# A change to a kernel

A Trainium2 kernel in raw Bass. Each change is traced through the code before it is run; then its result is given, and at the end why.

## The inputs

From the reference program:

~~~python
D_MODEL = 1024
BATCH = 1
SEQ = 512
DEPTH = 1
DEC_BATCH = 8
DEC_SEQ = 8
PAST_LEN = 4096
PAGE_SIZE = 128
MIX_WIDTH = D_MODEL
SGU_WIDTH = MIX_WIDTH // 2
CONV_WIDTH = MIX_WIDTH - SGU_WIDTH
SGU_HEADS = 4
SGU_HEAD_DIM = SGU_WIDTH // SGU_HEADS
CHUNK = 128
CONV_K = 31
MEM_TOKENS = 256
X_HEADS = 4
X_HEAD_DIM = D_MODEL // X_HEADS
FFN_DIM = 4 * D_MODEL
IN_COLS = 2 * SGU_WIDTH + 2 * CONV_WIDTH
EPS = 1e-6
kernel_name = 'hymba_sgu_conformer_macaron_decoder_step'
_drawn_inputs = setup_inputs
def setup_inputs(seed: int = 0) -> dict:
    key = jax.random.key(seed)
    ks = iter(jax.random.split(key, 48))
    def nrm(shape, scale):
        return jax.random.normal(next(ks), shape, jnp.float32) * scale
    def gain(shape):
        return 1.0 + nrm(shape, 0.02)
    L = DEPTH
    d = D_MODEL
    return {
        'x_prompt': nrm((BATCH, SEQ, d), 1.0),
        'x_sample': nrm((DEC_BATCH, DEC_SEQ, d), 1.0),
        'mem_prompt': nrm((BATCH, MEM_TOKENS, d), 1.0),
        'cache_mem_k': nrm((L, DEC_BATCH, MEM_TOKENS, X_HEADS, X_HEAD_DIM), 1.0),
        'cache_mem_v': nrm((L, DEC_BATCH, MEM_TOKENS, X_HEADS, X_HEAD_DIM), 1.0),
        'state_conv': nrm((L, DEC_BATCH, CONV_K - 1, CONV_WIDTH), 0.5),
        'ffn1_g_pre': gain((L, d)),
        'ffn1_w_gate': nrm((L, d, FFN_DIM), d ** -0.5),
        'ffn1_w_up': nrm((L, d, FFN_DIM), d ** -0.5),
        'ffn1_w_down': nrm((L, FFN_DIM, d), FFN_DIM ** -0.5),
        'ffn1_g_post': gain((L, d)),
        'mix_g_pre': gain((L, d)),
        'mix_w_in': nrm((L, d, IN_COLS), d ** -0.5),
        'sgu_ln_g': gain((L, SGU_WIDTH)),
        'sgu_ln_b': nrm((L, SGU_WIDTH), 0.02),
        'sgu_w_s': nrm((L, SGU_HEADS, CHUNK, CHUNK), CHUNK ** -0.5),
        'sgu_b_s': 1.0 + nrm((L, SGU_HEADS, CHUNK), 0.02),
        'conv_w': nrm((L, CONV_K, CONV_WIDTH), CONV_K ** -0.5),
        'conv_b': nrm((L, CONV_WIDTH), 0.02),
        'conv_ln_g': gain((L, CONV_WIDTH)),
        'conv_ln_b': nrm((L, CONV_WIDTH), 0.02),
        'mix_w_out': nrm((L, MIX_WIDTH, d), MIX_WIDTH ** -0.5),
        'mix_g_post': gain((L, d)),
        'mem_g': gain((L, d)),
        'xattn_g_pre': gain((L, d)),
        'xattn_w_q': nrm((L, d, X_HEADS * X_HEAD_DIM), d ** -0.5),
        'xattn_w_k': nrm((L, d, X_HEADS * X_HEAD_DIM), d ** -0.5),
        'xattn_w_v': nrm((L, d, X_HEADS * X_HEAD_DIM), d ** -0.5),
        'xattn_w_o': nrm((L, X_HEADS * X_HEAD_DIM, d), (X_HEADS * X_HEAD_DIM) ** -0.5),
        'xattn_g_post': gain((L, d)),
        'ffn2_g_pre': gain((L, d)),
        'ffn2_w_gate': nrm((L, d, FFN_DIM), d ** -0.5),
        'ffn2_w_up': nrm((L, d, FFN_DIM), d ** -0.5),
        'ffn2_w_down': nrm((L, FFN_DIM, d), FFN_DIM ** -0.5),
        'ffn2_g_post': gain((L, d)),
    }
def setup_inputs(seed=0):
    import zlib
    import numpy as np
    out = dict(_drawn_inputs(seed))
    spreads = {}
    factors = {'ffn1_g_pre': 3.885,
     'ffn1_g_post': 5.909,
     'sgu_ln_g': 8.091,
     'sgu_ln_b': 8.57,
     'sgu_b_s': 4.702,
     'conv_b': 4.197,
     'conv_ln_g': 7.084,
     'conv_ln_b': 8.0,
     'mix_g_post': 4.064,
     'mem_g': 2.911,
     'xattn_g_pre': 4.992,
     'xattn_g_post': 18.973,
     'ffn2_g_pre': 28.985,
     'ffn2_g_post': 47.087}
    for name, (base, spread) in spreads.items():
        noise = np.random.default_rng([zlib.crc32(name.encode()), seed]).standard_normal(out[name].shape)
        drawn = base * np.exp(spread * noise) if base else spread * noise
        out[name] = __import__('jax').numpy.asarray(drawn.astype(out[name].dtype))
    for name, factor in factors.items():
        out[name] = (out[name] * factor).astype(out[name].dtype)
    return out
~~~

## The kernel

This version passes the check below. Parts that the changes do not touch are left out, as marked.

~~~python
from contextlib import ExitStack
import concourse.bass as bass
from concourse import mybir
F32 = mybir.dt.float32
F32R = mybir.dt.float32r
ACT = mybir.ActivationFunctionType
ALU = mybir.AluOpType
AX_X = mybir.AxisListType.X
ds = bass.ds
PARTS = 2
PDT = F32R
PRODUCTS = [(0, 0), (0, 1), (1, 0)]
P = 128
D = 1024
KT = D // P
FFN = 4096
SEQ = 512
NB = 8
DEC = 8
T = SEQ + NB * DEC
HALF = T // 2
FOLD = T // 4
BLOCKS = FFN // D
MEM = 256
MT = MEM // P
HEADS = 4
SGW = 512
CW = 512
CT = CW // P
TAPS = 31
LEFT = TAPS - 1
GLU_S = LEFT + SEQ
GLU_W = GLU_S + NB * (LEFT + DEC)
EPS = 1e-6
TT = 5
JOBS_PER_BLOCK = 3 * KT
SLABS_PER_BLOCK = JOBS_PER_BLOCK // 2
GROUPS = 8
KH = KT // 2
RAW = 2
P1, P5, P6, P2, P7, P4, P3 = range(7)
def token_tile(i):
    return i * P, (P if i < 4 else NB * DEC)
class Plan:
# ... lines 45 to 48 left out
        self.base = {}
    def job_run(self, name, count):
        self.base[name] = (self.jobs, self.n)
        self.jobs += count
        self.n += count
# ... lines 54 to 57 left out
def make_plan():
    pl = Plan()
# ... lines 60 to 70 left out
    pl.job_run("k2", 2)
    pl.job_run("sv2", 1)
    pl.use("vt1")
    pl.job_run("sv3", 1)
    pl.use("vt2")
    pl.job_run("u0", 1)
    pl.use("vt3")
    pl.job_run("u1", 1)
# ... lines 79 to 87 stand in the diff
    pl.job_run("q", 8)
    for i in range(4):
        pl.use(f"sc{i}")
        for b in (2 * i, 2 * i + 1):
# ... lines 92 to 102 left out
def build(nc, a, out):
    pl = make_plan()
# ... lines 105 to 113 left out
    with ctx:
# ... lines 115 to 131 left out
        def sem(name):
            return ctx.enter_context(nc.semaphore(name))
# ... lines 134 to 137 left out
        convw = sb("convw", [P, CT, TAPS + 1])
# ... lines 139 to 148 left out
        bst, bag = small[:, 40:70], small[:, 70:80]
        vrs, rc = small[:, 80:85], small[:, 85:90]
        h = sb("h", [P, KT, T])
        raw = sb("raw", [P, RAW, KT, 256])
# ... lines 153 to 161 stand in the diff
                   [("pT_", [P, 8, SEQ], F32), ("vx", [P, 2, MT, D], F32)],
                   [("vT", [P, KT, MEM], F32), ("ktok", [P, MT, D], F32)],
                   [("a0", [P, above], F32), ("xin", [P, TT, D], F32)],
                   [("a1", [P, above], F32), ("sv", [P, TT, SGW], F32), ("glu", [P, CT, GLU_W], F32)],
                   [("a2", [P, above], F32), ("memraw", [P, MT, D], F32)],
                   [("a3", [P, above], F32), ("kring", [P, 3, MT, D], F32)],
# ... lines 168 to 183 stand in the diff
        slots = [ctx.enter_context(nc.psum_tensor(f"slot{i}", [P, 2, 512], F32)) for i in range(4)]
        HI0 = {"ffn1": 0, "mix": KT * BLOCKS, "att": KT * BLOCKS + 8, "ffn2": KT * BLOCKS + 8 + KT + 1}
        MID0 = {"ffn1": 0, "mix": KT * BLOCKS, "ffn2": KT * BLOCKS + 8}
        GATE0 = {"ffn1": 0, "glu0": 2, "glu1": 4, "ffn2": 6}
# ... lines 188 to 193 left out
        t1, t2, k1, k2 = slice(0, HALF), slice(HALF, T), slice(KH, KT), slice(0, KH)
# ... lines 195 to 200 left out
        convb, clg, clb = ([gvec[:, CV0 + 4 * i + t:CV0 + 4 * i + t + 1] for t in range(CT)] for i in range(3))
        slot_free = [sem(f"slot_free{i}") for i in range(4)]
        job_done = sem("job_done")
        filled = sem("filled")
        loaded = [sem(f"loaded{i}") for i in range(RAW)]
        whi, wlo = sem("whi"), sem("wlo")
        ld_small, ld_cw, ld_ws, ld_bs, ld_ln, ld_st = (sem(f"ld_{x}") for x in ("small", "cw", "ws", "bs", "ln", "st"))
        ld_rest = sem("ld_rest")
        ld_mem, ld_xs, ld_bd = sem("ld_mem"), sem("ld_xs"), sem("ld_bd")
        ld_x = [sem(f"ld_x{i}") for i in range(4)]
        ld_k = [sem(f"ld_k{i}") for i in range(4)]
        ld_v = [sem(f"ld_v{i}") for i in range(5)]
        id_set, const_set, masked, bd_zero, glu_zero, eps_set = (
            sem(x) for x in ("id_set", "const_set", "masked", "bd_zero", "glu_zero", "eps_set"))
        mem_sq, mem_rt, mem_rs, mem_n = (sem(x) for x in ("mem_sq", "mem_rt", "mem_rs", "mem_n"))
        gate_out, gate_scaled, k_stored, v_stored = (sem(x) for x in ("gate_out", "gate_scaled", "k_stored", "v_stored"))
        normed, turned_b, b_hi, b_lo = sem("normed"), sem("turned_b"), sem("b_hi"), sem("b_lo")
        a11_hi, q13_hi, q2_hi, a2_hi, q4_hi = (sem(x) for x in ("a11_hi", "q13_hi", "q2_hi", "a2_hi", "q4_hi"))
        a11_lo, q13_lo, q2_lo, a2_lo, q4_lo = (sem(x) for x in ("a11_lo", "q13_lo", "q2_lo", "a2_lo", "q4_lo"))
        q13_sum, q2_sum, q4_sum = (sem(x) for x in ("q13_sum", "q2_sum", "q4_sum"))
        p1_done, p5_done, p6_done, p2_done, p7_done, p4_done = (sem(f"p{i}_done") for i in (1, 5, 6, 2, 7, 4))
        p1_copied, p6_copied, p7_copied, c22_done = (sem(x) for x in ("p1_copied", "p6_copied", "p7_copied", "c22_done"))
        c21_silu, c11_silu, c22_silu = (sem(x) for x in ("c21_silu", "c11_silu", "c22_silu"))
        c21_mul, c11_mul, c22_mul = (sem(x) for x in ("c21_mul", "c11_mul", "c22_mul"))
        gated, mid_hi, mid_ready = sem("gated"), sem("mid_hi"), sem("mid_ready")
        sums = {}
        for s, parts in (("pre", ("squared", "recip", "added", "summed", "hi", "ready")),
                         ("post", ("squared", "recip", "added", "scaled", "done"))):
            made = {x: sem(f"{s}_{x}") for x in parts}
            for i in range(1, 5):
                sums[f"{s}{i}"] = made
        sums["cmean"] = {"summed": sem("cmean_summed")}
        sums["cvar"] = {x: sem(f"cvar_{x}") for x in ("squared", "recip", "summed")}
        NORMS = ("pre1", "post1", "pre2", "cvar", "post2", "pre3", "post3", "pre4", "post4")
        rooted, spread = sem("rooted"), sem("spread")
        PER_NORM = {"squared": KT, "recip": 1, "summed": 3, "hi": KT, "ready": KT, "scaled": KT, "done": KT}
        def normed_to(s, x, count):
            if s[0] != "p":
                return sums[s][x], count
            each = (4 if s.startswith("pre") else KT - 2) if x == "added" else PER_NORM[x]
            return sums[s][x], (int(s[-1]) - 1) * each + count
# ... lines 242 to 247 stand in the diff
            sem(x) for x in ("qs_zero", "qs_ready", "ps_zero", "s_exp", "os_ready"))
        vs_used, gs_ready = sem("vs_used"), sem("gs_ready")
        stored, y_stored = sem("stored"), sem("y_stored")
        y_turned, y_out_a, y_out_v = (sem(x) for x in ("y_turned", "y_out_a", "y_out_v"))
# ... lines 252 to 272 left out
        def wait_use_freed(eng, u):
            eng.wait_ge(slot_free[u % 4], u // 4 + 1)
        def wait_freed(eng, name):
            wait_use_freed(eng, pl.aux[name][1])
# ... lines 277 to 280 left out
        VECTORS = ([(8 * k, 8, a[name].rearrange("l (t p) -> (l t) p", p=P)) for k, name in enumerate(GAINS)]
                   + [(CV0 + 4 * k, 4, a[name].rearrange("l (t p) -> (l t) p", p=P))
                      for k, name in enumerate(("conv_b", "conv_ln_g", "conv_ln_b"))])
# ... lines 284 to 287 left out
                   + [("xattn_w_v", c * 256) for c in range(4)]
                   + [("mix_w_out", c * 256) for c in range(4)]
                   + [("xattn_w_q", c * 256) for c in range(4)] + [("xattn_w_o", c * 256) for c in range(4)])
# ... lines 291 to 297 stand in the diff
        WINOGRAD = [pl.base[name][0] + b * JOBS_PER_BLOCK + i for name in ("ffn1", "ffn2") for b in range(BLOCKS)
                    for i in range(0 if b else GROUPS, 2 * GROUPS)]
        def prepared(J):
            return J - sum(j < J for j in KV) - sum(j < J for j in WINOGRAD)
# ... lines 302 to 313 left out
        def group_use(name, g):
            return pl.base[name][1] + 2 * g
        def group_count(name, g, b):
# ... lines 317 to 322 stand in the diff
            return raw[:, s % RAW, k2, 0:P]
        def a2_of(s):
            return raw[:, s % RAW, k2, :].rearrange("p k (c n) -> p c k n", c=2)
        def a21_twice(s):
            return raw[:, s % RAW, k1, P:2 * P].unsqueeze(1).to_broadcast([P, 2, KH, P])
# ... lines 328 to 331 left out
        def _(sp):
# ... lines 333 to 379 left out
            sp.dma_start(xin[0:NB * DEC, 4], x_s).then_inc(ld_xs, 16)
# ... lines 381 to 395 left out
            sp.dma_start(y_sample.rearrange("b s d -> (b s) d"), ytok[0:NB * DEC, 4]).then_inc(y_stored, 16)
# ... lines 397 to 401 left out
        def _(pool):
# ... lines 403 to 420 left out
            for b in range(NB):
                o = slice(b * DEC, (b + 1) * DEC)
                pool.dma_start(bd[o, :, o], wsT[0:DEC, :, 0:DEC]).then_inc(ld_bd, 16)
            def ffn(name):
                def add_weights(g, b):
# ... lines 426 to 428 left out
                    nc.gpsimd.tensor_tensor(a11_of(s), a11_of(s), q13[:, 0], ALU.add).then_inc(q2_sum, 1)
                    pool.wait_ge(q2_lo, group_count(name, g, b))
                    nc.gpsimd.tensor_tensor(a11_of(s), a12_of(s), a11_of(s), ALU.add).then_inc(q4_sum, 1)
# ... lines 432 to 438 left out
            nc.gpsimd.memset(glu[:, :, 0:LEFT], 0.0).then_inc(glu_zero, 1)
            pool.wait_ge(job_done, pl.base["glu0"][0])
            pool.dma_start(straw[:, :, :], a["state_conv"].rearrange("l (g b) k c -> (b k) (l g) c", g=2)).then_inc(ld_st, 16)
            pool.dma_start(lng[:, :], a["sgu_ln_g"].partition_broadcast(P).rearrange("p l c -> p (l c)")).then_inc(ld_ln, 16)
            pool.dma_start(lnb[:, :], a["sgu_ln_b"].partition_broadcast(P).rearrange("p l c -> p (l c)")).then_inc(ld_ln, 16)
            pool.dma_start(cs_s[0, :, 0:LEFT - DEC, :], a["state_conv"][0, :, DEC:LEFT, :]).then_inc(stored, 16)
            pool.wait_ge(ld_ln, 32)
            for i in range(TT):
                m = token_tile(i)[1]
                pool.wait_ge(sv_n, i + 1)
                nc.gpsimd.tensor_tensor(sv[0:m, i], sv[0:m, i], lng[0:m, :], ALU.mult).then_inc(sv_g, 1)
                pool.wait_ge(sv_g, i + 1)
                nc.gpsimd.tensor_tensor(sv[0:m, i], sv[0:m, i], lnb[0:m, :], ALU.add).then_inc(sv_b, 1)
            pool.wait_ge(sv_b, TT)
            pool.dma_start(cv_p[0, 0, :, :], sv[:, 3]).then_inc(stored, 16)
            pool.dma_start(cv_s.rearrange("l b s c -> (l b s) c"), sv[0:NB * DEC, 4]).then_inc(stored, 16)
            for name, dst, rows, done in (("ktok", mem_k_o, ktok, k_stored), ("vtok", mem_v_o, vtok, v_stored)):
                for t in range(MT):
                    wait_freed(pool, f"{name}{t}")
                pool.dma_start(dst.rearrange("l b (t p) h d -> p (l b t) (h d)", p=P), rows[:, :, :]).then_inc(done, 16)
# ... lines 459 to 461 left out
            pool.dma_start(cs_s[0, :, LEFT - DEC:LEFT, :], osm[0:NB * DEC, :]).then_inc(stored, 16)
            pool.wait_ge(stored, 16 * 5)
            for b in range(NB):
# ... lines 465 to 470 left out
                dst = kring[:, b % 4] if b % 4 < 3 else k3[:, :, :]
                pool.dma_start(dst, ck[b].rearrange("(t p) d -> p t d", p=P)).then_inc(ld_k[b % 4], 16)
                if b == 3:
                    nc.gpsimd.memset(qs[:, :, :, :], 0.0).then_inc(qs_zero, 1)
            for b in range(NB):
# ... lines 476 to 483 left out
                dst = vx[:, b - 3] if 3 <= b < 5 else kring[:, b % 5]
                pool.dma_start(dst, cv[b].rearrange("(t p) d -> p t d", p=P)).then_inc(ld_v[b % 5], 16)
            ffn("ffn2")
        @block.scalar
        def _(act):
            def prepare(J, b=0, products=None):
# ... lines 490 to 497 left out
                elif J >= 2:
                    act.wait_ge(job_done, two_before(J) + 1 + b * JOBS_PER_BLOCK)
                nc.scalar.activation(wp[:, J % 2, 0], raw[:, s % RAW, :, (J % 2) * P:(J % 2 + 1) * P], ACT.Copy)\
                    .then_inc(whi, 1)
            def copy_job(name, i, dst, cols=None):
# ... lines 503 to 509 stand in the diff
                free(nc.scalar.activation(dst if cols else halves(dst), src, ACT.Copy), u)
            def square(name, t, src):
                if t >= 2:
# ... lines 513 to 530 left out
            def pre_norm(post, pre, g, job, kind="plain", dst=n):
                for t in range(KT):
                    if post:
                        act.wait_ge(*normed_to(post, "done", t + 1))
                    elif t in (0, 3):
                        prepare(t // 3)
                    nc.scalar.activation(dst[:, 0, t], h[:, t], ACT.Copy, scale=gain[g][t]).then_inc(sums[pre]["hi"], 1)
# ... lines 538 to 549 left out
            def ffn(name, post, beside=None):
                J0, u0 = pl.base[name]
                def b_high(dst, src):
                    nc.scalar.activation(dst, src, ACT.Copy).then_inc(b_hi, 1)
                def high(tile, src):
                    nc.scalar.activation(mid[:, 0, tile], src, ACT.Copy).then_inc(mid_hi, 1)
# ... lines 556 to 583 left out
                def high_a11(g, b):
                    nc.scalar.activation(wu[:, P1, 0], a11_of(slab_in(g, b)), ACT.Copy).then_inc(a11_hi, 1)
                def high_q13(g, b):
                    act.wait_ge(q13_sum, group_count(name, g, b))
                    nc.scalar.activation(wu[:, P5:P7 + 1:P7 - P5, 0], q13[:, :, :, :], ACT.Copy).then_inc(q13_hi, 1)
                def high_q2(g, b):
                    act.wait_ge(q2_sum, group_count(name, g, b))
                    nc.scalar.activation(wu[:, P6, 0], a11_of(group_slab(name, g)), ACT.Copy).then_inc(q2_hi, 1)
                def high_a2(g, b):
                    nc.scalar.activation(wu[:, P2:P4 + 1:P4 - P2, 0], a2_of(group_slab(name, g)), ACT.Copy).then_inc(a2_hi, 1)
                def high_q4(g, b):
                    act.wait_ge(q4_sum, group_count(name, g, b))
                    nc.scalar.activation(wu[:, P3, 0], a11_of(group_slab(name, g)), ACT.Copy).then_inc(q4_hi, 1)
                def copy_p1(g, b):
                    act.wait_ge(p1_done, group_count(name, g, b))
                    nc.scalar.activation(part1, slot(group_use(name, g))[:, 0, 0:HALF], ACT.Copy).then_inc(p1_copied, 1)
                def copy_p6(g, b):
                    act.wait_ge(p6_done, group_count(name, g, b))
                    nc.scalar.activation(part6[g % 2], slot(group_use(name, g))[:, 0, 0:HALF], ACT.Copy).then_inc(p6_copied, 1)
                def copy_p7(g, b):
                    act.wait_ge(p7_done, group_count(name, g, b))
                    nc.scalar.activation(part7, slot(group_use(name, g))[:, 0, 0:HALF], ACT.Copy).then_inc(p7_copied, 1)
# ... lines 606 to 615 left out
                def silu_rest(g, b):
# ... lines 617 to 619 left out
                    nc.scalar.activation(gate_c[:, 1, t2], gate_c[:, 1, t2], ACT.Silu, scale=-1.0).then_inc(c22_silu, 1)
# ... lines 621 to 641 left out
                def groups(g0, b):
                    for g in range(g0, GROUPS):
                        last, after_up = g == GROUPS - 1, g % 2 == 0 and g > g0
# ... lines 645 to 719 left out
            wait_aux(act, "convw")
# ... lines 721 to 724 left out
            def memory_roots():
# ... lines 726 to 731 left out
                nc.scalar.activation(mss, mss, ACT.Sqrt, scale=1.0 / D, bias=epst[:, 0:1]).then_inc(mem_rt, 1)
            ffn("ffn1", "post1", memory_roots)
            for t in range(MT):
                wait_aux(act, f"mem{t}")
                for kt in range(KT):
                    ins = nc.scalar.activation(memT[:, kt, t * P:(t + 1) * P], eight(aux(f"mem{t}"))[:, kt, :], ACT.Copy,
                                               scale=gain["mem_g"][kt])
# ... lines 739 to 743 left out
            for r in range(2):
                wait_aux(act, f"state{r}")
                if r == 0:
                    act.wait_ge(glu_zero, 1)
                for ct in range(CT):
                    dst = glu[:, ct, GLU_S + 38 * 4 * r:GLU_S + 38 * 4 * (r + 1)].rearrange("p (b k) -> p b k", b=4)[:, :, 0:LEFT]
# ... lines 750 to 758 stand in the diff
            free_aux(nc.scalar.activation(rc[0:NB * DEC, 4:5], aux("rcol")[0:NB * DEC, 1, 0:1], ACT.Copy), "rcol")
            def v_turned(t):
                wait_aux(act, f"vt{t}")
                if t == 0:
                    wait_freed(act, "rcol")
                for i in range(TT):
                    m = token_tile(i)[1]
                    ins = nc.scalar.activation(sv[0:m, i, t * P:(t + 1) * P], flat(aux(f"vt{t}"))[0:m, i * P:(i + 1) * P],
                                               ACT.Copy, scale=rc[0:m, i:i + 1])
                free_aux(ins, f"vt{t}")
            for t in range(2):
                copy_job("k0", t, kT[:, t], MEM)
            for t in range(4):
                if t >= 2:
                    wait_aux(act, f"vt{t - 2}")
                copy_job(f"sv{t}", 0, sq[:, t % 2])
                if t:
                    v_turned(t - 1)
# ... lines 777 to 782 stand in the diff
            for e in range(2, 4):
                wait_use_freed(act, pl.base["glu1"][1] + e)
            for ct in range(CT):
                src = glu[:, ct, GLU_S:GLU_W].rearrange("p (b k) -> p b k", b=NB)[:, :, LEFT:LEFT + DEC]
                ins = nc.scalar.activation(gsm[:, ct].rearrange("p (b k) -> p b k", b=NB), src, ACT.Copy)
            ins.then_inc(gs_ready, 1)
            copy_job("k4", 0, kT[:, 4], MEM)
            act.wait_ge(sv_mv, TT)
            nc.scalar.activation(vrs[:, 0:4], bag[:, 1:8:2], ACT.Sqrt, bias=epst[:, 0:1])
# ... lines 792 to 798 stand in the diff
                    act.wait_ge(cc_ready, t + 1)
                else:
                    wait_freed(act, "cmean")
                if t >= 2:
                    act.wait_ge(*normed_to("cvar", "summed", t - 1))
                nc.scalar.activation(sq[:, t % 2], f[:, 4 + t], ACT.Square).then_inc(sums["cvar"]["squared"], 1)
            for t in range(4):
                if t == 1:
                    root("cvar", CW)
                act.wait_ge(gated, t + 1)
# ... lines 809 to 821 stand in the diff
                    free_aux(nc.scalar.activation(rows[:, t], flat(aux(f"{name}{t}")), ACT.Copy), f"{name}{t}")
            rows_turned("ktok", ktok)
            def project(job, post):
                for t in range(KT):
# ... lines 826 to 828 left out
                    square(post, t, slot(u)[:, :, 0:HALF])
# ... lines 830 to 843 left out
            for t in range(KT):
# ... lines 845 to 847 left out
                nc.scalar.activation(qs[:, t].rearrange("p g (b c) -> p g b c", b=4)[:, :, :, 0:DEC],
                                     f[:, t, SEQ:T].rearrange("p (g b k) -> p g b k", g=2, b=4), ACT.Copy).then_inc(qs_ready, 1)
# ... lines 850 to 892 left out
            nc.scalar.activation(os_[:, 0], aux("pvs")[:, 0, 0:MEM], ACT.Copy).then_inc(os_ready, 1)
# ... lines 894 to 907 left out
            nc.scalar.activation(ytok[0:NB * DEC, 4], flat(aux("y4"))[0:NB * DEC, :], ACT.Copy).then_inc(y_out_a, 1)
        @block.vector
        def _(dve):
            V = nc.vector
            def prepare(J, b=0):
# ... lines 913 to 918 left out
                V.tensor_tensor(wp[:, J % 2, 1], raw[:, s % RAW, :, (J % 2) * P:(J % 2 + 1) * P],
                                wp[:, J % 2, 0].bitcast(F32), ALU.subtract).then_inc(wlo, 1)
# ... lines 921 to 928 left out
            def reciprocal(name):
                dve.wait_ge(rooted, NORMS.index(name) + 1)
                V.reciprocal(folded[:, :], folded[:, :]).then_inc(sums[name]["recip"], 1)
                if name != "cvar":
                    wait_freed(dve, name)
            def low_part(pre, g, t, dst=n):
                dve.wait_ge(*normed_to(pre, "hi", t + 1))
                V.scalar_tensor_tensor(out=dst[:, 1, t], in0=h[:, t], scalar=gain[g][t], in1=dst[:, 0, t].bitcast(F32),
                                       op0=ALU.mult, op1=ALU.subtract).then_inc(sums[pre]["ready"], 1)
                if t % 2:
# ... lines 939 to 941 left out
                    V.tensor_tensor(acc[:, :], sq[:, 0], sq[:, 1], ALU.add).then_inc(sums[pre]["added"], 1)
            def post_norm(post, g, pre=None, gpre=None, dst=n):
                reciprocal(post)
                for t in range(KT + 2):
                    if t < KT:
                        V.scalar_tensor_tensor(out=f[:, t], in0=f[:, t], scalar=gain[g][t], in1=R[:, :],
                                               op0=ALU.mult, op1=ALU.mult).then_inc(sums[post]["scaled"], 1)
                    if 1 <= t <= KT:
                        dve.wait_ge(*normed_to(post, "scaled", t))
                        V.tensor_tensor(h[:, t - 1], h[:, t - 1], f[:, t - 1], ALU.add).then_inc(sums[post]["done"], 1)
# ... lines 952 to 959 left out
            def scale_gate(name, e):
                dve.wait_ge(gate_out, GATE0[name] + e + 1)
                V.tensor_tensor(sil[:, e], sil[:, e], R[:, :], ALU.mult).then_inc(gate_scaled, 1)
            def ffn(name, post, g_pre, beside=None):
                J0, u0 = pl.base[name]
                def b_low(k, dst, src):
                    dve.wait_ge(b_hi, 8 * STAGE[name] + k + 1)
                    V.tensor_tensor(dst[:, 1], src, dst[:, 0].bitcast(F32), ALU.subtract).then_inc(b_lo, 1)
                def low(tile, src):
                    dve.wait_ge(mid_hi, HI0[name] + tile + 1)
                    V.tensor_tensor(mid[:, 1, tile], src, mid[:, 0, tile].bitcast(F32), ALU.subtract).then_inc(mid_ready, 1)
# ... lines 971 to 973 left out
                def first_pair():
# ... lines 975 to 977 left out
                    for t in range(KT):
                        V.scalar_tensor_tensor(out=f[:, t], in0=h[:, t], scalar=gain[g_pre][t], in1=R[:, :],
                                               op0=ALU.mult, op1=ALU.mult).then_inc(normed, 1)
# ... lines 981 to 997 left out
                def second_pair():
                    base = 4 * STAGE[name]
                    dve.wait_ge(b_lo, 8 * STAGE[name] + 4)
                    V.tensor_tensor(B11, B11, B12, ALU.subtract).then_inc(turned_b, 1)
# ... lines 1002 to 1030 left out
                def low_q13(g, b):
                    dve.wait_ge(q13_hi, group_count(name, g, b))
                    V.tensor_tensor(wu[:, P5:P7 + 1:P7 - P5, 1], q13[:, :, :, :], wu[:, P5:P7 + 1:P7 - P5, 0].bitcast(F32),
                                    ALU.subtract).then_inc(q13_lo, 1)
# ... lines 1035 to 1038 left out
                def low_a2(g, b):
                    dve.wait_ge(a2_hi, group_count(name, g, b))
                    V.tensor_tensor(wu[:, P2:P4 + 1:P4 - P2, 1], a2_of(group_slab(name, g)),
                                    wu[:, P2:P4 + 1:P4 - P2, 0].bitcast(F32), ALU.subtract).then_inc(a2_lo, 1)
# ... lines 1043 to 1063 left out
                def multiply_c21(g, b):
                    dve.wait_ge(c21_silu, pair_count(name, g, b))
                    dve.wait_ge(p4_done, group_count(name, g, b))
                    V.scalar_tensor_tensor(out=up_c[:, 1, t1], in0=slot(group_use(name, g))[:, 0, 0:HALF], scalar=-1.0,
                                           in1=gate_c[:, 1, t1], op0=ALU.mult, op1=ALU.mult).then_inc(c21_mul, 1)
                def multiply_first(g, b):
# ... lines 1070 to 1072 left out
                    V.tensor_tensor(up_c[:, 0], up_c[:, 0], gate_c[:, 0], ALU.mult).then_inc(c11_mul, 1)
                def multiply_c22(g, b):
# ... lines 1075 to 1077 left out
                    V.scalar_tensor_tensor(out=up_c[:, 1, t2], in0=up_c[:, 1, t2], scalar=-1.0, in1=gate_c[:, 1, t2],
                                           op0=ALU.mult, op1=ALU.mult).then_inc(c22_mul, 1)
# ... lines 1080 to 1095 left out
                def groups(g0, b):
                    for g in range(g0, GROUPS):
                        last, after_up = g == GROUPS - 1, g % 2 == 0 and g > g0
# ... lines 1099 to 1163 left out
                last = BLOCKS - 1
# ... lines 1165 to 1183 left out
            def memory_rows():
                dve.wait_ge(mem_rt, 1)
                V.reciprocal(mss, mss).then_inc(mem_rs, 1)
                dve.wait_ge(mem_rs, 1)
                for t in range(MT):
                    V.tensor_scalar(memraw[:, t], memraw[:, t], mss[:, t:t + 1], None, ALU.mult).then_inc(mem_n, 1)
# ... lines 1190 to 1192 left out
            def glu_gate(g, e):
                J, u = pl.base[f"glu{g}"]
                take_scaled(sil[:, e], J + e, u + e)
                if g or e:
                    prepare(J + e + 2)
            def glu_value(g, e):
                J, u = pl.base[f"glu{g}"]
                ct = 2 * g + e
                src = slot(u + 2 + e)
                dve.wait_ge(gate_scaled, GATE0[f"glu{g}"] + e + 1)
                dve.wait_ge(job_done, J + 2 + e + 1)
                V.tensor_tensor(glu[:, ct, LEFT:LEFT + HALF], src[:, 0, 0:HALF], sil[:, e, 0:HALF], ALU.mult)
                rest = SEQ - HALF
                V.tensor_tensor(glu[:, ct, LEFT + HALF:LEFT + SEQ], src[:, 1, 0:rest], sil[:, e, HALF:SEQ], ALU.mult)
                dst = glu[:, ct, GLU_S:GLU_W].rearrange("p (b k) -> p b k", b=NB)[:, :, LEFT:LEFT + DEC]
                free(V.tensor_tensor(dst, src[:, 1, rest:HALF].rearrange("p (b k) -> p b k", b=NB),
                                     sil[:, e, SEQ:T].rearrange("p (b k) -> p b k", b=NB), ALU.mult), u + 2 + e)
                prepare(two_behind(J + 2 + e))
# ... lines 1211 to 1233 stand in the diff
                def step():
                    J, u = pl.base[f"u{t}"]
                    take_scaled(f[:, t], J, u)
                    if t < 2:
                        prepare(J + 2)
                return step
            for e in range(2):
                glu_gate(0, e)
            scale_gates(0)
            for e in range(2):
                glu_value(0, e)
# ... lines 1245 to 1272 stand in the diff
                                             in1=halves(f[:, 4 + t]), op0=ALU.mult, op1=ALU.add)
                if t < CT - 1:
                    ins.then_inc(cc_ready, 1)
                else:
                    free_aux(ins, "cmean")
            def gated_low(t):
                dve.wait_ge(mid_hi, HI0["mix"] + t + 1)
                V.tensor_tensor(mid[:, 1, t], sil[:, t % 2], mid[:, 0, t].bitcast(F32), ALU.subtract).then_inc(mid_ready, 1)
            dve.wait_ge(ld_bs, 16)
            for t in range(4):
# ... lines 1283 to 1292 left out
                V.tensor_tensor(s, s, f[:, t], ALU.mult).then_inc(gated, 1)
# ... lines 1294 to 1299 left out
            for t in range(CT):
                V.tensor_tensor(f[:, 4 + t], f[:, 4 + t], R[:, :], ALU.mult).then_inc(cn_ready, 1)
# ... lines 1302 to 1330 left out
            def scale_rows(i):
                c = slice(4 * i, 4 * i + 4)
                wait_freed(dve, f"sc{i}")
                V.reciprocal(sm[:, c], sm[:, c]).then_inc(rs_ready, 1)
# ... lines 1335 to 1338 left out
            for i in range(4):
                wait_aux(dve, f"sc{i}")
                V.tensor_reduce(mx[:, 4 * i:4 * i + 4], flat(aux(f"sc{i}")).rearrange("p (h m) -> p h m", h=HEADS),
                                AX_X, ALU.max, negate=True).then_inc(mx_ready, 1)
# ... lines 1343 to 1353 left out
            for r in range(2):
                V.tensor_reduce(smx[:, r:r + 1], psm[:, r], AX_X, ALU.max, negate=True).then_inc(smx_ready, 1)
            for r in range(2):
                dve.wait_ge(s_exp, r + 1)
                V.reciprocal(ssm[:, r:r + 1], ssm[:, r:r + 1]).then_inc(srs_ready, 1)
                dve.wait_ge(srs_ready, r + 1)
                V.tensor_scalar(psm[:, r], psm[:, r], ssm[:, r:r + 1], None, ALU.mult).then_inc(sp_ready, 1)
# ... lines 1361 to 1379 left out
        def _(pe):
# ... lines 1381 to 1398 left out
            def memory_jobs(name, count):
                for i in range(count):
                    J, u = pl.base[name][0] + i, pl.base[name][1] + i
                    s = J // 2
                    wait_slot(pe, u)
                    pe.wait_ge(loaded[s % RAW], 16 * (s // RAW + 1))
                    for kt in range(KT):
                        ins = pe.matmul(slot(u)[:, 0, 0:MEM], raw[:, s % RAW, kt, (J % 2) * P:(J % 2 + 1) * P], memT[:, kt, :],
                                        start=kt == 0, stop=kt == KT - 1)
                    ins.then_inc(job_done, 1)
# ... lines 1409 to 1470 left out
            def ffn(name, pre):
# ... lines 1472 to 1519 left out
                def block_of(g0, b):
# ... lines 1521 to 1539 left out
                    first = start_job(name, 16, b)
# ... lines 1541 to 1591 left out
            def turn_v(t):
                wait_use_freed(pe, pl.base[f"sv{t}"][1])
# ... lines 1594 to 1609 left out
            def spatial(heads):
                pe.wait_ge(sv_b, TT)
                pe.wait_ge(masked, 1)
                pe.wait_ge(ld_bd, 16 * NB)
                for hd in heads:
                    name, cols = f"sg{hd}", slice(hd * P, (hd + 1) * P)
                    wait_slot(pe, pl.aux[name][1])
                    for c in range(4):
# ... lines 1618 to 1626 stand in the diff
                pe.wait_ge(*normed_to("cvar", "squared", t + 1))
# ... lines 1628 to 1634 stand in the diff
            turn_rows("ktok", kT)
# ... lines 1636 to 1643 stand in the diff
            turn("glup", [(aux("glup")[0:LEFT, 0, ct * P:(ct + 1) * P], glu[:, ct, SEQ:SEQ + LEFT]) for ct in range(CT)])
            pe.wait_ge(gs_ready, 1)
            turn("glus", [(aux("glus")[0:NB * DEC, 0, ct * P:(ct + 1) * P], gsm[:, ct, :]) for ct in range(CT)])
            jobs_normed("q", "pre3", KT)
# ... lines 1648 to 1700 left out
            for b in range(NB):
# ... lines 1702 to 1708 left out
                ins.then_inc(vs_used if b < NB - 1 else filled, 1)
# ... lines 1710 to 1723 left out
            for kt in range(KT):
                pe.wait_ge(*normed_to("post4", "done", kt + 1))
# ... lines 1726 to 1757 left out
~~~

## The check

Each version is built for the chip and then run in the instruction-level simulator with its race detector on. The run must end, and the outputs must be finite and agree with the reference within bounds. A version can fail by a data race, a semaphore race, a deadlock, NaN or inf, wrong values, a read of memory that it has not written, or a refusal by the build. The simulator fills memory that was never written with NaN and refuses most reads of bytes that still belong to an earlier tile.

## Change 1, to the kernel above

~~~diff
--- before.py
+++ after.py
@@ -79,9 +79,9 @@
     pl.job_run("u2", 1)
     pl.job_run("u3", 1)
     pl.job_run("k4", 4)
-    pl.job_run("v0", 6)
+    pl.job_run("v0", 4)
     pl.use("cmean", "sg0", "sg1", "cvar", "sg2", "sg3")
-    pl.job_run("v6", 2)
+    pl.job_run("v4", 4)
     pl.use("ktok0", "ktok1")
     pl.job_run("out", 8)
     pl.use("post2", "vtok0", "vtok1", "glup", "glus", "pre3")
@@ -153,9 +153,10 @@
         rr = views("region_r", [("R", [P, T], F32), ("acc", [P, T], F32)], [("part", [P, 4, HALF], F32)])
         rw = views("region_w", [("wp", [P, 2, PARTS, KT, P], PDT), ("kT", [P, KT, MEM], F32), ("vtok", [P, MT, D], F32)],
                    [("wu", [P, 7, PARTS, KH, P], PDT), ("q13", [P, 2, KH, P], F32)],
-                   [("wp_", [P, 2, PARTS, KT, P], PDT), ("b12", [P, PARTS, KH, HALF], PDT)])
+                   [("wp_", [P, 2, PARTS, KT, P], PDT), ("b12", [P, PARTS, KH, HALF], PDT)],
+                   [("wp__", [P, 2, PARTS, KT, P], PDT), ("kT_", [P, KT, MEM], F32), ("memT", [P, KT, MEM], F32)])
         R, acc, part = (rr[k] for k in ("R", "acc", "part"))
-        wp, kT, vtok, wu, q13, b12 = (rw[k] for k in ("wp", "kT", "vtok", "wu", "q13", "b12"))
+        wp, kT, vtok, wu, q13, b12, memT = (rw[k] for k in ("wp", "kT", "vtok", "wu", "q13", "b12", "memT"))
         above = PARTS * KT * T
         ra = views("region_a", [("nb", [P, 7, PARTS, KH, HALF], PDT)], [("n", [P, PARTS, KT, T], PDT)],
                    [("pT", [P, 8, SEQ], F32), ("kts", [P, 2, KT, MEM], F32)],
@@ -168,16 +169,18 @@
                    [("a4", [P, above], F32), ("ytok", [P, TT, D], F32)])
         rm = views("region_mid", [("mid", [P, PARTS, KT, T], PDT)],
                    [("prob", [P, 2, HEADS, MEM], F32), ("k3", [P, MT, D], F32), ("qs", [P, KT, 2, 4 * 40], F32)],
-                   [("spare0", [P, 4, T], F32), ("lng", [P, SGW], F32), ("lnb", [P, SGW], F32), ("straw", [120, 2, CW], F32),
-                    ("spare1", [P, 8 * T - 2 * SGW - 2 * CW], F32), ("memT", [P, KT, MEM], F32)])
+                   [("taps0", [P, TAPS, NB * DEC], F32), ("spare0", [P, 4 * T - TAPS * NB * DEC], F32),
+                    ("lng", [P, SGW], F32), ("lnb", [P, SGW], F32), ("straw", [120, 2, CW], F32),
+                    ("taps1", [P, TAPS, NB * DEC], F32), ("spare1", [P, 8 * T - 2 * SGW - 2 * CW - TAPS * NB * DEC], F32)])
         rf = views("region_f", [("f", [P, KT, T], F32)],
                    [("ps", [P, MT, 2, HEADS, 4 * 40], F32)],
                    [("wsr", [P, 4, P], F32), ("graw", [84, P], F32), ("cwraw", [TAPS, CW], F32)])
         rt = views("region_t", [("sq", [P, 2, T], F32), ("sil", [P, 2, T], F32)],
                    [("psm", [P, 2, MEM], F32), ("os", [P, 2, MEM], F32)])
         nb, n, pT, kts, vx, vT, ktok = (ra[k] for k in ("nb", "n", "pT", "kts", "vx", "vT", "ktok"))
-        mid, prob, k3, qs, memT = rm["mid"], rm["prob"], rm["k3"], rm["qs"], rm["memT"]
+        mid, prob, k3, qs = rm["mid"], rm["prob"], rm["k3"], rm["qs"]
         lng, lnb, straw = rm["lng"], rm["lnb"], rm["straw"]
+        taps = (rm["taps0"], rm["taps1"])
         f, ps, wsr, graw, cwraw = (rf[k] for k in ("f", "ps", "wsr", "graw", "cwraw"))
         xin, memraw, sv, glu, kring, ytok = (ra[k] for k in ("xin", "memraw", "sv", "glu", "kring", "ytok"))
         sq, sil, psm, os_ = (rt[k] for k in ("sq", "sil", "psm", "os"))
@@ -242,6 +245,7 @@
         sv_st, sv_mv, sv_rt, sv_rs, sv_n, sv_g, sv_b = (
             sem(x) for x in ("sv_st", "sv_mv", "sv_rt", "sv_rs", "sv_n", "sv_g", "sv_b"))
         conv_step, cc_ready, cn_ready, act_b = (sem(x) for x in ("conv_step", "cc_ready", "cn_ready", "act_b"))
+        taps_scaled, taps_added = sem("taps_scaled"), sem("taps_added")
         mx_ready, rs_ready, p_ready = sem("mx_ready"), sem("rs_ready"), sem("p_ready")
         smx_ready, srs_ready, sp_ready = sem("smx_ready"), sem("srs_ready"), sem("sp_ready")
         qs_zero, qs_ready, ps_zero, s_exp, os_ready = (
@@ -291,7 +295,7 @@
         def static_slab(s):
             name, c = between[s - pl.base["glu0"][0] // 2]
             return w2[name].rearrange("(t p) c -> p t c", p=P)[:, :, c:c + 256]
-        KV = [j for name, count in (("k0", 2), ("k2", 2), ("k4", 4), ("v0", 6), ("v6", 2))
+        KV = [j for name, count in (("k0", 2), ("k2", 2), ("k4", 4), ("v0", 4), ("v4", 4))
               for j in range(pl.base[name][0], pl.base[name][0] + count)]
         def is_kv(J):
             return J in KV
@@ -317,6 +321,10 @@
             return 28 * STAGE[name] - 4 + g + 1 + b * GROUPS
         def pair_count(name, g, b):
             return 14 * STAGE[name] - 2 + g // 2 + 1 + b * (GROUPS // 2)
+        def sample_window(ct, k):
+            return glu[:, ct, GLU_S:GLU_W].rearrange("p (b k) -> p b k", b=NB)[:, :, k:k + DEC]
+        def tap_of(ct, k):
+            return taps[ct % 2][:, k, :].rearrange("p (b k) -> p b k", b=NB)
         def a11_of(s):
             return raw[:, s % RAW, k1, 0:P]
         def a12_of(s):
@@ -503,7 +511,7 @@
                 J, u = pl.base[name][0] + i, pl.base[name][1] + i
                 if not is_kv(J):
                     prepare(two_behind(J))
-                elif name == "v6":
+                elif name == "v4" and i >= 2:
                     prepare(J + 2)
                 act.wait_ge(job_done, J + 1)
                 src = slot(u)[:, 0, 0:cols] if cols else slot(u)[:, :, 0:HALF]
@@ -750,9 +758,24 @@
                     src = aux(f"state{r}")[:, 0, ct * P:ct * P + 120].rearrange("p (b k) -> p b k", b=4)
                     ins = nc.scalar.activation(dst, src, ACT.Copy)
                 free_aux(ins, f"state{r}")
+            def scale_windows(ct, first, last):
+                if first == 1:
+                    wait_use_freed(act, pl.base[f"glu{ct // 2}"][1] + 2 + ct % 2)
+                    if ct == 0:
+                        wait_freed(act, "state0")
+                        wait_freed(act, "state1")
+                    if ct >= 2:
+                        act.wait_ge(taps_added, ct - 1)
+                for k in range(first, last):
+                    ins = nc.scalar.activation(tap_of(ct, k), sample_window(ct, k), ACT.Copy, scale=convw[:, ct, k:k + 1])
+                if last == TAPS:
+                    ins.then_inc(taps_scaled, 1)
             gates("glu1", 0, ACT.Sigmoid)
+            scale_windows(0, 1, 16)
             for e in range(2):
                 prepare(two_behind(pl.base["glu1"][0] + 2 + e))
+                scale_windows(e, 16 if e == 0 else 1, TAPS if e == 0 else 16)
+            scale_windows(1, 16, TAPS)
             wait_aux(act, "rcol")
             ins = nc.scalar.activation(rc[:, 0:4].unsqueeze(2), aux("rcol")[:, 0, :].rearrange("p (t c) -> p t c", c=P)[:, :, 0:1],
                                        ACT.Copy)
@@ -777,6 +800,7 @@
                 if t == 1:
                     for e in range(2):
                         copy_job("k2", e, kT[:, 2 + e], MEM)
+                scale_windows(2 + t // 2, 1 if t % 2 == 0 else 16, 16 if t % 2 == 0 else TAPS)
             prepare(pl.base["u0"][0] + 2)
             v_turned(3)
             prepare(pl.base["u1"][0] + 2)
@@ -792,7 +816,7 @@
             nc.scalar.activation(vrs[0:64, 4:5], bag[0:64, 9:10], ACT.Sqrt, bias=epst[0:64, 0:1]).then_inc(sv_rt, 1)
             for t in range(1, 4):
                 copy_job("k4", t, kT[:, 4 + t], MEM)
-            for t in range(6):
+            for t in range(4):
                 copy_job("v0", t, vT[:, t], MEM)
             for t in range(CT):
                 if t < CT - 1:
@@ -809,13 +833,15 @@
                 nc.scalar.activation(mid[:, 0, t], sil[:, t % 2], ACT.Copy).then_inc(mid_hi, 1)
             root_spread("cvar")
             for t in range(2):
-                copy_job("v6", t, vT[:, 6 + t], MEM)
+                copy_job("v4", t, vT[:, 4 + t], MEM)
             for t in range(CT):
                 act.wait_ge(cn_ready, t + 1)
                 nc.scalar.activation(f[:, 4 + t], f[:, 4 + t], ACT.Silu, scale=clg[t], bias=clb[t]).then_inc(act_b, 1)
             for t in range(CT):
                 act.wait_ge(act_b, t + 1)
                 nc.scalar.activation(mid[:, 0, 4 + t], f[:, 4 + t], ACT.Copy).then_inc(mid_hi, 1)
+            for t in range(2, 4):
+                copy_job("v4", t, vT[:, 4 + t], MEM)
             def rows_turned(name, rows):
                 for t in range(MT):
                     wait_aux(act, f"{name}{t}")
@@ -1211,23 +1237,32 @@
             def scale_gates(g):
                 for e in range(2):
                     scale_gate(f"glu{g}", e)
-            def conv(ct, beside, first=0, last=TAPS):
-                wait_use_freed(dve, pl.base[f"glu{ct // 2}"][1] + 2 + ct % 2)
-                samples = glu[:, ct, GLU_S:GLU_W].rearrange("p (b k) -> p b k", b=NB)
-                for k in range(first, last):
+            def conv(pair, beside):
+                for e in range(2):
+                    wait_use_freed(dve, pl.base[f"glu{pair}"][1] + 2 + e)
+                for k in range(TAPS):
                     for step in beside.get(k, ()):
                         step()
-                    done = 2 * (ct * TAPS + k)
-                    w = convw[:, ct, k:k + 1]
-                    ps_ = [(f[:, 4 + ct, 0:SEQ], glu[:, ct, k:k + SEQ]),
-                           (f[:, 4 + ct, SEQ:T].rearrange("p (b k) -> p b k", b=NB), samples[:, :, k:k + DEC])]
-                    for e, (dst, src) in enumerate(ps_):
+                    done = 2 * (pair * TAPS + k)
+                    for e in range(2):
+                        ct = 2 * pair + e
+                        w = convw[:, ct, k:k + 1]
+                        dst, src = f[:, 4 + ct, 0:SEQ], glu[:, ct, k:k + SEQ]
                         if k == 0:
                             V.tensor_scalar(dst, src, w, convb[ct], ALU.mult, ALU.add).then_inc(conv_step, 1)
+                            if pair:
+                                dve.wait_ge(taps_added, ct - 1)
+                            V.tensor_scalar(tap_of(ct, 0), sample_window(ct, 0), w, convb[ct], ALU.mult, ALU.add)
                         else:
                             dve.wait_ge(conv_step, done - 2 + e + 1)
                             V.scalar_tensor_tensor(out=dst, in0=src, scalar=w, in1=dst, op0=ALU.mult, op1=ALU.add)\
                                 .then_inc(conv_step, 1)
+            def add_windows(ct):
+                def step():
+                    dve.wait_ge(taps_scaled, ct + 1)
+                    V.tensor_reduce(f[:, 4 + ct, SEQ:T], taps[ct % 2][:, :, :].rearrange("p k n -> p n k"), AX_X, ALU.add)\
+                        .then_inc(taps_added, 1)
+                return step
             def after(name, i=0):
                 return lambda: prepare(two_behind(pl.base[name][0] + i))
             def take_u(t):
@@ -1245,28 +1280,29 @@
             wait_freed(dve, "state1")
             dve.wait_ge(glu_zero, 1)
             wait_freed(dve, "convw")
-            conv(0, {3: [lambda: glu_gate(1, 0)], 11: [lambda: glu_gate(1, 1)], 15: [lambda: scale_gates(1)],
-                     19: [lambda: glu_value(1, 0)], 27: [lambda: glu_value(1, 1)]})
-            conv(1, {7: [after("sv0")], 14: [after("sv1")], 29: [after("sv2")]})
-            conv(2, {5: [after("sv3")], 12: [take_u(0)], 19: [take_u(1)], 26: [take_u(2)]})
-            conv(3, {2: [take_u(3)]}, 0, 6)
-            wait_freed(dve, "vt3")
-            for i in range(TT):
-                m = token_tile(i)[1]
-                V.bn_stats(bst[0:m, 6 * i:6 * i + 6], sv[0:m, i]).then_inc(sv_st, 1)
-            for i in range(TT):
-                m = token_tile(i)[1]
-                dve.wait_ge(sv_st, i + 1)
-                V.bn_aggr(bag[0:m, 2 * i:2 * i + 2], bst[0:m, 6 * i:6 * i + 6]).then_inc(sv_mv, 1)
-            dve.wait_ge(sv_rt, 1)
-            V.reciprocal(vrs[:, 0:4], vrs[:, 0:4])
-            V.reciprocal(vrs[0:64, 4:5], vrs[0:64, 4:5]).then_inc(sv_rs, 1)
-            dve.wait_ge(sv_rs, 1)
-            for i in range(TT):
-                m = token_tile(i)[1]
-                V.tensor_scalar(sv[0:m, i], sv[0:m, i], bag[0:m, 2 * i:2 * i + 1], vrs[0:m, i:i + 1], ALU.subtract, ALU.mult)\
-                    .then_inc(sv_n, 1)
-            conv(3, {}, 6)
+            def spatial_rows():
+                wait_freed(dve, "vt3")
+                for i in range(TT):
+                    m = token_tile(i)[1]
+                    V.bn_stats(bst[0:m, 6 * i:6 * i + 6], sv[0:m, i]).then_inc(sv_st, 1)
+                for i in range(TT):
+                    m = token_tile(i)[1]
+                    dve.wait_ge(sv_st, i + 1)
+                    V.bn_aggr(bag[0:m, 2 * i:2 * i + 2], bst[0:m, 6 * i:6 * i + 6]).then_inc(sv_mv, 1)
+            def spatial_scale():
+                dve.wait_ge(sv_rt, 1)
+                V.reciprocal(vrs[:, 0:4], vrs[:, 0:4])
+                V.reciprocal(vrs[0:64, 4:5], vrs[0:64, 4:5]).then_inc(sv_rs, 1)
+                dve.wait_ge(sv_rs, 1)
+                for i in range(TT):
+                    m = token_tile(i)[1]
+                    V.tensor_scalar(sv[0:m, i], sv[0:m, i], bag[0:m, 2 * i:2 * i + 1], vrs[0:m, i:i + 1],
+                                    ALU.subtract, ALU.mult).then_inc(sv_n, 1)
+            conv(0, {3: [lambda: glu_gate(1, 0)], 6: [lambda: glu_gate(1, 1)], 8: [lambda: scale_gates(1)],
+                     9: [lambda: glu_value(1, 0)], 11: [lambda: glu_value(1, 1)], 14: [add_windows(0)], 18: [add_windows(1)],
+                     22: [after("sv0")], 27: [after("sv1")]})
+            conv(1, {1: [after("sv2")], 5: [after("sv3")], 9: [take_u(0)], 13: [take_u(1)], 16: [take_u(2)], 20: [take_u(3)],
+                     21: [spatial_rows], 23: [spatial_scale], 26: [add_windows(2)], 28: [add_windows(3)]})
             wait_aux(dve, "cmean")
             for t in range(CT):
                 ins = V.scalar_tensor_tensor(out=halves(f[:, 4 + t]), in0=aux("cmean")[:, :, 0:HALF], scalar=-1.0 / CW,
@@ -1618,9 +1654,10 @@
                         pe.matmul(aux(name)[:, 0, c * P:(c + 1) * P], sv[:, c, cols], wsT[:, hd, :], start=True, stop=True)
                     pe.matmul(aux(name)[:, 1, 0:NB * DEC], sv[0:NB * DEC, 4, cols], bd[:, hd, :], start=True, stop=True)\
                         .then_inc(filled, 1)
-            memory_jobs("v0", 6)
+            memory_jobs("v0", 4)
             for t in range(CT):
-                pe.wait_ge(conv_step, 2 * (t + 1) * TAPS)
+                pe.wait_ge(conv_step, 2 * (t // 2 + 1) * TAPS)
+                pe.wait_ge(taps_added, t + 1)
                 sum_tile("cmean", t, CT, f[:, 4 + t])
             spatial((0, 1))
             for t in range(CT):
@@ -1628,7 +1665,7 @@
                 sum_tile("cvar", t, CT, sq[:, t % 2])
             spatial((2, 3))
             spread_out("cvar")
-            memory_jobs("v6", 2)
+            memory_jobs("v4", 4)
             def turn_rows(name, src):
                 for t in range(MT):
                     turn(f"{name}{t}", [(eight(aux(f"{name}{t}"))[:, ft, :], src[:, ft, t * P:(t + 1) * P]) for ft in range(KT)])
@@ -1636,8 +1673,8 @@
             jobs("out", half_of(mid), lambda kt: pe.wait_ge(mid_ready, MID0["mix"] + kt + 1))
             sum_squares("post2")
             for e in range(2):
-                wait_use_freed(pe, pl.base["v0"][1] + 4 + e)
-                wait_use_freed(pe, pl.base["v6"][1] + e)
+                wait_use_freed(pe, pl.base["v4"][1] + e)
+                wait_use_freed(pe, pl.base["v4"][1] + 2 + e)
             turn_rows("vtok", vT)
             for e in range(4):
                 wait_use_freed(pe, pl.base["glu1"][1] + e)
~~~

### Trace

1. The diff, in order.
- Plan: `v0` 6→4, `v6` 2 → `v4` 4. Job numbers of the eight V jobs stay; PSUM uses for `cmean` to `sg3` come two earlier.
- `region_w`: new view puts `memT` after `wp__` and `kT_`.
- `region_mid`: `memT` leaves; `taps0`, `taps1` come in.
- Semaphores `taps_scaled`, `taps_added`.
- `KV`, `copy_job`: renamed; `v4` with `i >= 2` prepares J+2.
- ScalarE: `scale_windows`; V copies split 4, 2, 2, the last two after the `mid` copies.
- VectorE: `conv` by pairs, `add_windows`, spatial work as steps.
- PE: 4+4 V jobs, `cmean` waits, `vtok` waits.

2. Layout, in fp32 elements per partition. `region_w`: `wp` 2·2·8·128 = 4096, `kT` 4096–6144, `vtok` 6144–8192; `memT` takes the same 6144–8192, so nothing grows. `wu` is 0–7168, `q13` 7168–8192, `b12` 4096–6400. `region_mid`: `taps0` 0–1984, `spare0` 320 to 2304, `lng`, `lnb`, `straw` to 4352 as before, `taps1` 4352–6336, `spare1` 4608−2048−1984 = 576 to 6912. `mid` is 9216. Everything fits.

3. Can the `memT` write meet live `wu`, `q13` or `b12`? ACT writes it after `ffn("ffn1", ...)`, whose post norm squares the results of all the down jobs. PE finishes those after the group matmuls, and the Trainium skill's TensorE page has matmuls completing in program order. Pool's `q13[:, 0]` read goes through `q2_sum`, then `high_q2`; VectorE's through `q13_lo`, both towards PE. The exact PE waits lie in left-out lines, but those same lines already guard `kT`, which overlays `wu` as well. No conflict is printed.

4. Can `vtok` overwrite `memT` too early? The ACT write waits for `vtok` to be filled. PE fills it after `memory_jobs("v4", 4)`, the last `memT` reader. `prepare` writes only 0–4096. This closes.

5. Can `taps` meet `mid`? Before: ffn1's `mid` readers on PE precede the glu jobs. VectorE's first tap write is in `conv(0)`, after `glu_value(0, e)` waited on `job_done`; ACT's comes after `gates("glu1", ...)` and the glu0 slots' release. After: mix writes `mid[:, 0, 0:4]` (0–2304) following `gated`, and `mid[:, 1, 0:4]` is 4608–6912, over `taps1`. PE waits `taps_added` t+1 up to 4 before finishing `cmean`, and VectorE waits `cmean` before the `gated` work. All tap reads are finished. `qs` (4096–6656) comes later still, after the glus output has been stored.

6. Who writes each tap before the reduce? k=0 by VectorE `tensor_scalar`; k=1..30 by ACT in calls (1,16) and (16,31), the second incrementing `taps_scaled`. For ct=0, both calls surround one `prepare`; ct=1 has (1,16) at e=1 and (16,31) after; ct=2 at t=0,1; ct=3 at t=2,3. ACT is FIFO, so the fourth increment covers all. `dve.wait_ge(taps_scaled, ct + 1)` matches 1..4.

7. The k=0 tap write has no increment. Is its read by the reduce on the same engine safe? The VectorE page warns that DRAIN does not make this safe. At k=2, e=0 the wait is `conv_step` ≥ 3, reached only by the k=1, e=0 instruction, which follows both tap writes. The VectorE queue is FIFO, so completion of that later instruction covers them; `add_windows(0)` comes at k=14. For pair 1: done at k=2 is 66, wait 65, the reduces are at 26 and 28. Closed.

8. Reuse of taps: ct=2 writes `taps0` after `taps_added` ≥ 1, ct=3 writes `taps1` after ≥ 2, on both ACT and VectorE. ct=0 and 1 are first uses. Sole incrementer VectorE, in order 0,1,2,3.

9. `conv_step`: two increments a trip. k=1 waits 1 and 2; k=30 of pair 0 has done=60, waits 59 and 60; pair 1 k=1 has done=64, waits 63 and 64; the end is 124. PE waits 62, 62, 124, 124. The sample columns `f[:, 4+ct, SEQ:T]`, first written by the reduce, are covered by PE's `taps_added` wait. Later ACT and VectorE reads follow `cmean`.

10. Inputs of the windows: ct's glu use is awaited at `first == 1`; state copies into `glu` are awaited through `state0` and `state1`. `b` stride 38, k ≤ 30, window ends at 38: in bounds. Bias enters once, in tap 0. `convw` is old ACT work. Operands are fp32 SBUF, `[P,8,8]` patterns, `[P,1]` scale; the reduce runs along a free axis of 31. Partitions start at 0 everywhere. Legal.

11. Does ACT and VectorE interlocking deadlock? VectorE at k=8 needs ACT's glu1 sigmoids, which precede the new scaling. At t=0 ACT waits glu1 slot 2 (VectorE k=9) and `taps_added` 1 (k=14). Up to k=14 VectorE needs preparations for glu1's successors and `taps_scaled` 1, all issued by ACT before the sv loop. At t=2 ACT needs `taps_added` 2, from k=18, needing `taps_scaled` 2, earlier also. VectorE k=22 and 27 need ACT's preparations in `copy_job("sv0")` and `("sv1")`; pair 1 k=1,5 in sv2, sv3. Each comes before any wait on the VectorE step that it feeds.

12. Later: `take_u(0..3)` at 9,13,16,20 need u jobs; u3 reuses u0's slot, freed at 9. `spatial_rows` at 21 needs `vt3`, freed by ACT after u0. ACT then copies k4_0, whose slot was `vt3`'s, and waits `sv_mv` 5, which k=21 gives; `spatial_scale` at 23 needs `sv_rt`. k4_1 to k4_3 use u1..u3 slots. No cycle.

13. PSUM rotation: uses `cmean`, `sg0`, `sg1`, `cvar`, `sg2`, `sg3`, v4_0..3. v4_0 reuses `sg1`, v4_1 `cvar`, v4_2 `sg2`, v4_3 `sg3`; `ktok0` reuses v4_0, `out` v4_2. ACT copies v4_0 and v4_1 before the SiLUs, whose `cn_ready` does not wait on those copies in the printed lines. v4_2 prepares out0, v4_3 out1, the jobs v6 used to. VectorE's side is left out (1302–1330); if it waits for `whi` first, ACT's SiLUs and `mid` copies ahead of v4_2 need only `cn_ready` and `act_b`, already produced.

14. V rows: `vT` columns 0–3 and 4–7 are all written. PE waits v4_0..3, one use on each slot, which also implies all v0 uses. `KV` has the same job numbers, so `prepared` counts hold.

15. Weighing: no certain fault appears. The riskiest new access is the reduce's read of tap 0, closed by `dve.wait_ge(conv_step, done - 2 + e + 1)`, with the reuse guard `taps_added` next. Residual risk lies in left-out guards of `region_w` and VectorE's out preparation. The forecast is a pass.

Verdict before the run: it passes the check (chance of passing: 83 in 100).

### Result

The version passed the check. It also gave the right result on a Trainium2 chip.

## Why change 1 passed

A near version failed with a data race:

~~~text
RaceCondition: Single-core race (core 0)
WRITE(mid) without proper synchronization with prior op READ(memT) which is PE instruction #5359, but this WRITE is only synchronized with PE instructions through #5358.
Prior Instruction I-9373 :  PE Matmult wait:S[loaded1]>=512 out=[dt.float32@slot1_set:[[1024, 128], [1, 256]]] in=[dt.float32@memT_set:[[2048, 128], [1, 256]], dt.float32@raw_set+2176:[[4096, 128], [1, 128]]] start_tensor_calc=True stop_tensor_calc=False tile_size=(128, 128) tile_position=(0, 0) 
[cut]
~~~

From that version to this one:

~~~diff
--- before.py
+++ after.py
@@ -154,7 +154,8 @@
         rw = views("region_w", [("wp", [P, 2, PARTS, KT, P], PDT), ("kT", [P, KT, MEM], F32), ("vtok", [P, MT, D], F32)],
                    [("wu", [P, 7, PARTS, KH, P], PDT), ("q13", [P, 2, KH, P], F32)],
-                   [("wp_", [P, 2, PARTS, KT, P], PDT), ("b12", [P, PARTS, KH, HALF], PDT)])
+                   [("wp_", [P, 2, PARTS, KT, P], PDT), ("b12", [P, PARTS, KH, HALF], PDT)],
+                   [("wp__", [P, 2, PARTS, KT, P], PDT), ("kT_", [P, KT, MEM], F32), ("memT", [P, KT, MEM], F32)])
         R, acc, part = (rr[k] for k in ("R", "acc", "part"))
-        wp, kT, vtok, wu, q13, b12 = (rw[k] for k in ("wp", "kT", "vtok", "wu", "q13", "b12"))
+        wp, kT, vtok, wu, q13, b12, memT = (rw[k] for k in ("wp", "kT", "vtok", "wu", "q13", "b12", "memT"))
         above = PARTS * KT * T
         ra = views("region_a", [("nb", [P, 7, PARTS, KH, HALF], PDT)], [("n", [P, PARTS, KT, T], PDT)],
@@ -171,6 +172,5 @@
                    [("taps0", [P, TAPS, NB * DEC], F32), ("spare0", [P, 4 * T - TAPS * NB * DEC], F32),
                     ("lng", [P, SGW], F32), ("lnb", [P, SGW], F32), ("straw", [120, 2, CW], F32),
-                    ("taps1", [P, TAPS, NB * DEC], F32), ("spare1", [P, 8 * T - 2 * SGW - 2 * CW - TAPS * NB * DEC], F32),
-                    ("memT", [P, KT, MEM], F32)])
+                    ("taps1", [P, TAPS, NB * DEC], F32), ("spare1", [P, 8 * T - 2 * SGW - 2 * CW - TAPS * NB * DEC], F32)])
         rf = views("region_f", [("f", [P, KT, T], F32)],
                    [("ps", [P, MT, 2, HEADS, 4 * 40], F32)],
@@ -179,5 +179,5 @@
                    [("psm", [P, 2, MEM], F32), ("os", [P, 2, MEM], F32)])
         nb, n, pT, kts, vx, vT, ktok = (ra[k] for k in ("nb", "n", "pT", "kts", "vx", "vT", "ktok"))
-        mid, prob, k3, qs, memT = rm["mid"], rm["prob"], rm["k3"], rm["qs"], rm["memT"]
+        mid, prob, k3, qs = rm["mid"], rm["prob"], rm["k3"], rm["qs"]
         lng, lnb, straw = rm["lng"], rm["lnb"], rm["straw"]
         taps = (rm["taps0"], rm["taps1"])
~~~

The weak place is `memT` against `mid`. In the near version `memT` ends the third `region_mid` view at 6912–8960, while `mid[:, 1, 4:8]` is 6912–9216. Change 1 moves the last two V copies after ScalarE's `mid[:, 0, 4 + t]` copies, so `mid_hi` no longer implies that PE has finished `v4`. In the kernel before it, both `v6` copies waited on `job_done` ahead of the SiLUs and protected the same layout.

The message names a `mid` write and a PE matmul reading `memT`, synchronized only through #5358. `start_tensor_calc=True`, `raw_set+2176` and `loaded1>=512` give s = 63, J = 127, which is the last `v4` job if ffn1 has 96 jobs and each glu run four. By offset the writer is likely VectorE's low part of a tile 4–7; that line is left out, as is what orders it through #5358.

`("memT", [P, KT, MEM], F32)` in `region_w` (6144–8192) removes the overlap. The next user of those bytes, `vtok`, is written after `wait_aux`, and PE fills that after `memory_jobs("v4", 4)`. The rule, that overlapping accesses on two engines, one of them a write, need an ordering, comes from the message; the offsets come from the code.

The trace in hindsight. The forecast was right. Step 4 decided it: `vtok` follows PE's last `memT` reader. Recounted: `memT` 6144–8192, `taps1` 4352–6336, `conv_step` 62 and 124, v4_0 on `sg1`'s slot. Step 1 saw that the last two V copies now follow the `mid` copies, but no step connected this with `memT` leaving `region_mid`, which is what makes the reordering safe. Steps 3 and 13 rested on left-out lines (PE waits of ffn1, VectorE's preparation); the pass settles both for the simulator, and the right result on the chip agrees. Step 11's and 12's interlocks are settled too.

To carry over. When copies that waited on a producer's jobs are moved later, list which overlaid buffers those waits also protected, and compute in offsets whether the next writer still meets the old reader.
